# A change to a kernel

A Trainium2 kernel in Tile. Each change is traced through the code before it is run; then its result is given, and at the end why.

## The inputs

From the reference program:

~~~python
D_MODEL = 1024
BATCH = 1
SEQ = 128
DEPTH = 1
DEC_BATCH = 1
DEC_SEQ = 512
PAST_LEN = 256
GRID_W = 64
D_MIX = D_MODEL
D_A = D_MIX // 2
D_B = D_MIX - D_A
H_A = 4
H_B = 4
DV_A = D_A // H_A
DK_A = DV_A // 2
DV_B = D_B // H_B
DK_B = DV_B // 2
R_ALPHA = 16
TAU_GLA = 16.0
CONV_K = 3
CHUNK = 64
D_FF = 4 * D_MODEL
EPS = 1e-6
SPLIT_SIZES = (H_A * DK_A, H_A * DK_A, D_A, D_A, 2 * R_ALPHA,
               H_B * DK_B, H_B * DK_B, D_B, D_B, 4 * H_B)
D_IN = sum(SPLIT_SIZES)
kernel_name = "hybrid_gla_mlstm_diffusion_step"
_drawn_inputs = setup_inputs
def setup_inputs(seed: int = 0) -> dict:
    key = jax.random.key(seed)
    ks = jax.random.split(key, 24)
    f32 = jnp.float32
    def nrm(k, shape, scale):
        return jax.random.normal(k, shape, f32) * scale
    gate_offset = jnp.array([0.0, 3.0, 0.0, 3.0], f32)[None, :, None]
    return {
        "x_prompt": nrm(ks[0], (BATCH, SEQ, D_MODEL), 1.0),
        "x_sample": nrm(ks[1], (DEC_BATCH, DEC_SEQ, D_MODEL), 1.0),
        "c": nrm(ks[2], (DEC_BATCH, D_MODEL), 1.0),
        "state_gla": nrm(ks[3], (DEC_BATCH, DEPTH, 2, H_A, DK_A, DV_A), 0.5),
        "state_mlstm_C": nrm(ks[4], (DEC_BATCH, DEPTH, 2, H_B, DK_B, DV_B), 0.5),
        "state_mlstm_n": jnp.abs(nrm(ks[5], (DEC_BATCH, DEPTH, 2, H_B, DK_B), 0.5)),
        "state_mlstm_m": nrm(ks[6], (DEC_BATCH, DEPTH, 2, H_B), 0.5),
        "c_ctx": nrm(ks[7], (D_MODEL,), 1.0),
        "w_ada": nrm(ks[8], (DEPTH, D_MODEL, 6 * D_MODEL), 0.5 * D_MODEL ** -0.5),
        "b_ada": nrm(ks[9], (DEPTH, 6 * D_MODEL), 0.02),
        "norm1_w": 1.0 + nrm(ks[10], (DEPTH, D_MODEL), 0.02),
        "norm2_w": 1.0 + nrm(ks[11], (DEPTH, D_MODEL), 0.02),
        "w_in": nrm(ks[12], (DEPTH, D_MODEL, D_IN), D_MODEL ** -0.5),
        "w_alpha2": nrm(ks[13], (DEPTH, 2, R_ALPHA, H_A * DK_A), R_ALPHA ** -0.5),
        "b_alpha": nrm(ks[14], (DEPTH, 2, H_A * DK_A), 0.1),
        "b_mgate": gate_offset + nrm(ks[15], (DEPTH, 4, H_B), 0.1),
        "conv_w": nrm(ks[16], (DEPTH, CONV_K, CONV_K, 2 * H_B * DK_B), 1.0 / CONV_K),
        "gnorm_a_w": 1.0 + nrm(ks[17], (DEPTH, D_A), 0.02),
        "gnorm_b_w": 1.0 + nrm(ks[18], (DEPTH, D_B), 0.02),
        "w_out": nrm(ks[19], (DEPTH, D_MIX, D_MODEL), D_MIX ** -0.5),
        "w_ff1": nrm(ks[20], (DEPTH, D_MODEL, D_FF), D_MODEL ** -0.5),
        "w_ff2": nrm(ks[21], (DEPTH, D_FF, D_MODEL), D_FF ** -0.5),
        "final_norm_w": 1.0 + nrm(ks[22], (D_MODEL,), 0.02),
    }
def setup_inputs(seed=0):
    import zlib
    import numpy as np
    out = dict(_drawn_inputs(seed))
    spreads = {}
    factors = {'state_gla': 8.0,
     'state_mlstm_C': 8.0,
     'state_mlstm_n': 21.42,
     'state_mlstm_m': 8.0,
     'norm2_w': 6.131,
     'gnorm_a_w': 32.727,
     'gnorm_b_w': 40.258,
     'final_norm_w': 8.044}
    for name, (base, spread) in spreads.items():
        noise = np.random.default_rng([zlib.crc32(name.encode()), seed]).standard_normal(out[name].shape)
        drawn = base * np.exp(spread * noise) if base else spread * noise
        out[name] = __import__('jax').numpy.asarray(drawn.astype(out[name].dtype))
    for name, factor in factors.items():
        out[name] = (out[name] * factor).astype(out[name].dtype)
    return out
~~~

## The kernel

This version passes the check below. Parts that the changes do not touch are left out, as marked.

~~~python
from contextlib import ExitStack
import numpy as np
import concourse.bacc as bacc
import concourse.bass as bass
import concourse.tile as tile
from concourse import mybir
from concourse._compat import with_exitstack
from concourse.bass_utils import run_bass_kernel_spmd
F32 = mybir.dt.float32
F32R = mybir.dt.float32r
BF16 = mybir.dt.bfloat16
U8 = mybir.dt.uint8
AF = mybir.ActivationFunctionType
ALU = mybir.AluOpType
PSUM = bass.MemoryType.PSUM
P = 128
D = 1024
NT = 5
T = NT * P
KT = D // P
EPS = 1e-6
SPANS = ((0, 384), (384, 640))
HALF = 320
HE = HALF + 2
CONDS = ((0, 0, P), (1, P, T))
GW = 64
AHEAD = 2
ROWS = 8
NEG = -1.0e30
MAIN_SET = "natural_log_exp_and_others"
CB_COND, CB_N1, CB_N2, CB_BAL, CB_CONV, CB_GN, CB_BIG, CB_BFG, CB_M0, CB_BA, CB_FN, CB_SC, CB_W = 0, 256, 264, 272, 276, 312, 320, 321, 322, 323, 371, 379, 381
KB_ID, KB_LM, KB_W = 0, 128, 320
def const_blob():
    k = np.zeros((P, KB_W), np.float32)
    k[:, KB_ID:KB_ID + P] = np.eye(P)
    s32 = (np.arange(P) % 32)[:, None]
    t32 = np.arange(32)[None, :]
    for i, m in enumerate((1, 2, 4, 8, 16)):
        k[:, KB_LM + 32 * i:KB_LM + 32 * (i + 1)] = (s32 // (2 * m) == t32 // (2 * m)) & (s32 // m != t32 // m)
    k[:, KB_LM + 160:KB_LM + 192] = s32 == t32
    return k
@with_exitstack
def hybrid_step(ctx: ExitStack, tc: tile.TileContext, I, O):
# ... lines 44 to 46 left out
    tt = dve.tensor_tensor
    stt = dve.scalar_tensor_tensor
    mm = nc.tensor.matmul
    dramp = ctx.enter_context(tc.tile_pool(name="dramp", bufs=1, space=bass.MemoryType.DRAM))
    const = ctx.enter_context(tc.tile_pool(name="const", bufs=1))
    hp = ctx.enter_context(tc.tile_pool(name="hp", bufs=1))
    stp = ctx.enter_context(tc.tile_pool(name="stp", bufs=2))
    whp = ctx.enter_context(tc.tile_pool(name="whp", bufs=3))
    wlp = ctx.enter_context(tc.tile_pool(name="wlp", bufs=3))
    sm = ctx.enter_context(tc.tile_pool(name="sm", bufs=4))
    pm = ctx.enter_context(tc.tile_pool(name="pm", bufs=3, space=PSUM))
    pxx = ExitStack()
    pools = {"px": pxx.enter_context(tc.tile_pool(name="pxs", bufs=3, space=PSUM, reuse_waits="tile"))}
    def bank(name):
        return pm.tile([P, 512], F32, tag="mm", name=name)
    def xbank(name):
        return pools["px"].tile([P, 512], F32, tag="mx", name=name)
    order = mybir.DependencyInfo(mybir.DependencyClass.NoSync, mybir.DependencyReason.DATA)
    tables = {"set": None, "users": []}
    def behind(late, early):
        tc.add_manual_dep(late, early.name, order, reason="issue order")
    def act(out, in_, func, **kw):
        ins = nc.scalar.activation(out, in_, func, **kw)
        if func in (AF.Exp, AF.Ln, AF.Silu, AF.Sigmoid):
            behind(ins.ins, tables["set"])
            tables["users"].append(ins.ins)
        return ins
    def act_set(name):
        ins = nc.scalar.preload_act_table_set(name).ins
        for u in tables["users"]:
            behind(ins, u)
        tables["set"], tables["users"] = ins, []
    def load(out, src):
        tc.keep_in_program_order(nc.sync.dma_start(out=out, in_=src))
    act_set("silu_and_others")
    cb = const.tile([P, CB_W], F32, name="cb")
    kb = const.tile([P, KB_W], F32, name="kb")
    ident = kb[:, KB_ID:KB_ID + P]
    def split_l(dst, src, hi, eng=None):
        return (eng or dve).tensor_tensor(out=dst, in0=src, in1=hi.bitcast(F32), op=ALU.subtract)
    wpools = [(whp, wlp)]
# ... lines 88 to 94 left out
    def fetch():
        src, scale = todo.pop(0)
        st = stp.tile([P, 1024], F32, tag="st", name="st")
# ... lines 98 to 100 left out
        wh = hp_.tile([P, 1024], F32R, tag="wh", name="wh")
        wl = lp_.tile([P, 1024], F32R, tag="wl", name="wl")
# ... lines 103 to 113 left out
    def weights():
        with tc.high_priority():
            while todo and len(ready) <= AHEAD:
                fetch()
        return ready.pop(0)
    def three(out, ah, al, bh, bl, start, stop, skip=False):
        mm(out, lhsT=ah, rhs=bh, start=start, stop=False, skip_group_check=skip)
        mm(out, lhsT=ah, rhs=bl, start=False, stop=False, skip_group_check=skip)
        mm(out, lhsT=al, rhs=bh, start=False, stop=stop, skip_group_check=skip)
    def rstd(ss, n, width, name):
        v = sm.tile([P, width], F32, tag="rs_v%d" % width, name=name + "_v")
        ts(out=v, in0=ss, scalar1=1.0 / n, scalar2=EPS, op0=ALU.mult, op1=ALU.add)
        r = sm.tile([P, width], F32, tag="rs_r%d" % width, name=name + "_r")
        act(r, v, AF.Ln)
        act(r, r, AF.Exp, scale=-0.5)
        t = sm.tile([P, width], F32, tag="rs_t%d" % width, name=name + "_t")
        tt(out=t, in0=r, in1=r, op=ALU.mult)
        stt(out=t, in0=t, scalar=-0.5, in1=v, op0=ALU.mult, op1=ALU.mult)
        stt(out=r, in0=t, scalar=1.5, in1=r, op0=ALU.add, op1=ALU.mult)
        return r
    def sum_mm(ps, parts, lo, hi, start=True, stop=True):
        for i, a in enumerate(parts):
            mm(ps[:, 0:hi - lo], lhsT=ones, rhs=a[:, lo:hi], start=start and i == 0, stop=stop and i == len(parts) - 1)
    def rstd_all(ps, r, v, t, lo, hi):
        n = hi - lo
        s = slice(lo, hi)
        act(r[:, s], ps[:, 0:n], AF.Ln, scale=1.0 / D, bias=eps)
        ts(out=v[:, s], in0=ps[:, 0:n], scalar1=1.0 / D, scalar2=EPS, op0=ALU.mult, op1=ALU.add)
        act(r[:, s], r[:, s], AF.Exp, scale=-0.5)
        tt(out=t[:, s], in0=r[:, s], in1=r[:, s], op=ALU.mult)
        stt(out=t[:, s], in0=t[:, s], scalar=-0.5, in1=v[:, s], op0=ALU.mult, op1=ALU.mult)
        stt(out=r[:, s], in0=t[:, s], scalar=1.5, in1=r[:, s], op0=ALU.add, op1=ALU.mult)
    eps = const.tile([P, 1], F32, name="eps")
    nc.gpsimd.memset(eps, EPS)
    ones = const.tile([P, P], F32, name="ones")
    nc.gpsimd.memset(ones, 1.0)
    twos = const.tile([P, 32], F32, name="twos")
    nc.gpsimd.memset(twos, 2.0)
    wz = const.tile([P, 512], BF16, name="wz")
    nc.gpsimd.memset(wz, 0.0)
    hH = hp.tile([P, KT, T + 2], F32R, name="hH")
    hL = hp.tile([P, KT, T + 2], F32R, name="hL")
    AB = const.tile([P, 6, KT, 2], F32, name="AB")
    SH1, SC1, G1, SH2, SC2, G2 = range(6)
    sc = const.tile([P, KT, 32], F32, name="sc")
    su = ExitStack()
    sup = su.enter_context(tc.tile_pool(name="sup", bufs=1, reuse_waits="tile"))
    wx = sup.tile([P, KT, 48], F32, name="wx")
    xT = sup.tile([P, KT, T], F32, name="xT")
# ... lines 163 to 168 left out
    wal0 = sup.tile([96, 512], F32, name="wal0")
    wal = const.tile([96, 512], F32R, name="wal")
# ... lines 171 to 173 left out
    b1c = const.tile([P, 2, KT], F32, name="b1c")
# ... lines 175 to 177 left out
    for k in range(KT):
        jk = sup.tile([P, T], F32, tag="jk", bufs=4, name="jk")
# ... lines 180 to 183 left out
    r1 = sup.tile([P, T], F32, name="r1")
    v1 = sup.tile([P, T], F32, name="v1")
    sqt = sup.tile([P, T], F32, name="sqt")
    def modulate(src, k):
        tmp = sup.tile([P, T], F32, tag="mt", bufs=2, name="mt")
        for cnd, lo, hi in CONDS:
            a, b = AB[:, SC1, k, cnd:cnd + 1], AB[:, SH1, k, cnd:cnd + 1]
            stt(out=tmp[:, lo:hi], in0=src[:, lo:hi], scalar=a, in1=r1[:, lo:hi], op0=ALU.mult, op1=ALU.mult)
            act(hH[:, k, lo:hi], tmp[:, lo:hi], AF.Identity, bias=b)
            stt(out=hL[:, k, lo:hi], in0=tmp[:, lo:hi], scalar=b, in1=hH[:, k, lo:hi].bitcast(F32),
                op0=ALU.add, op1=ALU.subtract)
    def ada_mm(pa, rnd, sts, n=512):
        m = 1024 // n
        for i in range(4):
            mm(pa[32 * i:32 * i + 32, 0:n], lhsT=sc[:, 4 * rnd + i, :],
               rhs=sts[i // m][:, n * (i % m):n * (i % m) + n], start=(rnd == 0), stop=(rnd == 1))
# ... lines 200 to 202 left out
        pt = xbank("adat")
# ... lines 204 to 209 left out
            def bc(ap):
                return ap[:, k].unsqueeze(2).to_broadcast([P, n, 2])
# ... lines 212 to 219 left out
    def feat_banks(name):
        a, b, c_ = bank(name + "a"), bank(name + "b"), bank(name + "c")
        return ((a[:, 0:384], c_[:, 0:256]), (b[:, 0:384], c_[:, 256:512]))
    def feat_flags(k, f, hf):
        return k == 0 and (hf == 0 or f == 0), k == KT - 1 and (hf == 0 or f == 1)
    wxs = sup.tile([P, KT, 112], F32R, name="wxs")
    nc.gpsimd.memset(wxs.bitcast(F32), 0.0)
    b0 = feat_banks("b0")
    bx = [pools["px"].tile([P, 512], F32, tag="bx%d" % i, bufs=1, name="bx%d" % i) for i in range(2)]
    w0 = []
    def ada_first(k):
        sts = []
        for r in range(2):
            st = sup.tile([P, 1024], F32, tag="sta", bufs=8, name="sta")
# ... lines 234 to 239 left out
        if k % 2 == 0:
            q = k // 2
            st0 = sup.tile([P, 512], F32, tag="st0", bufs=2, name="st0")
            s = slice(512 * (q % 2), 512 * (q % 2) + 512)
            load(st0, I["win0"][0, q // 2, :, s])
            if q % 2 == 0:
                w0.append((whp.tile([P, 1024], F32R, tag="wh", name="wh0"),
                           wlp.tile([P, 1024], F32R, tag="wl", name="wl0")))
# ... lines 248 to 253 left out
    def ada_first_cols(k, pa):
        ada_cols(pa, ((SH1, k, 1), (SC1, k, 1)), sup.tile([P, 256], F32, tag="mr", bufs=2, name="mr"))
    def first_mm(k):
        wh0, wl0 = w0[k // 4]
        for i, (w, h) in enumerate(((wh0, hH), (wl0, hH), (wh0, hL))):
            for f in range(2):
                o = (k % 4) * 256 + f * P
                for hf, (lo, hi) in enumerate(SPANS):
                    first, last = feat_flags(k, f, hf)
                    mm(b0[f][hf], lhsT=w[:, o:o + P], rhs=h[:, k, lo:hi], start=first and i == 0, stop=last and i == 2)
    def keep_warm(n):
        for i in range(n):
            mm(bx[0], lhsT=wz[:, 0:P], rhs=wz, start=True, stop=True)
    def extra_mm(k):
        for hf, (lo, hi) in enumerate(SPANS):
            for hl in (0, 1) if k == 0 else (1, 0):
                m = 48 if hl else 112
                mm(bx[hf][0:m, 0:hi - lo], lhsT=wxs[:, k, 0:m], rhs=(hH, hL)[hl][:, k, lo:hi],
                   start=k == 0 and not hl, stop=k == KT - 1 and not hl)
# ... lines 273 to 278 left out
        for hf, (lo, hi) in enumerate(SPANS):
            rstd_all(sps[hf], r1, v1, sqt, lo, hi)
        pas = {}
        def ada_next(*ks):
            for k in ks:
                if k < KT:
                    pas[k] = ada_first(k)
# ... lines 286 to 304 left out
    def evac_qk(pair, p, both=False):
        for f in range(2):
            for hf, (lo, hi) in enumerate(SPANS):
                o, w = zqk[:, p, 1 - f, lo:hi], 0.125 if f == 0 else 1.0
                if both and hf == 1:
                    ts(out=o, in0=pair[f][hf], scalar1=w, scalar2=None, op0=ALU.mult)
                else:
                    act(o, pair[f][hf], AF.Copy, scale=w)
# ... lines 313 to 318 left out
    keep = keep_st.enter_context(tc.tile_pool(name="keep", bufs=1, side="right", reuse_waits="tile"))
    big = mix.enter_context(tc.tile_pool(name="big", bufs=1, reuse_waits="tile"))
    t2p = mix.enter_context(tc.tile_pool(name="t2p", bufs=8, reuse_waits="tile"))
    def t2(name, n=512, dt=F32):
        return t2p.tile([P, n], dt, tag="t2", name=name)
    zqk = keep.tile([P, 2, 2, T], F32, tag="P1", name="zqk")
    igT = big.tile([P, T], F32, tag="igT", name="igT")
    lfT = big.tile([P, T], F32, tag="lfT", name="lfT")
    for t_ in (igT, lfT):
        nc.gpsimd.memset(t_, 0.0)
    gr = big.tile([48, T], F32, tag="gr", name="gr")
    ras = big.tile([96, T], F32R, tag="E", bufs=3, name="ras")
    for hf, (lo, hi) in enumerate(SPANS):
        n = hi - lo
        act(gr[:, lo:hi], bx[hf][64:112, 0:n], AF.Copy)
        tt(out=gr[:, lo:hi], in0=bx[hf][0:48, 0:n], in1=gr[:, lo:hi], op=ALU.add)
# ... lines 335 to 340 left out
    pools["px"] = pxx.enter_context(tc.tile_pool(name="px", bufs=4, space=PSUM, reuse_waits="tile"))
    pools["ada"] = pxx.enter_context(tc.tile_pool(name="pada", bufs=1, space=PSUM, reuse_waits="tile"))
# ... lines 343 to 345 left out
    def ada_steps():
        for b in range(4):
            pa = pools["ada"].tile([P, 512], F32, tag="ada", name="ada2")
            for rnd in range(2):
                with tc.high_priority():
                    sts = []
                    for kk in range(2):
                        st = stp.tile([P, 1024], F32, tag="sta", name="sta2")
# ... lines 354 to 361 left out
    def h_part(k, lo, hi):
        return hH[:, k, lo:hi], hL[:, k, lo:hi]
# ... lines 364 to 395 left out
    def proj_tok(dst, mixin=False, halves=(0, 1)):
        for hf in halves:
            proj_half("pt",
                      lambda c, n, a: act(dst[:, c:c + n, 256 * hf:256 * hf + 256], a, AF.Copy), mixin)
    rm = big.tile([P, T], F32, tag="rm", name="rm")
    nc.gpsimd.memset(rm, 1.0)
    nc.gpsimd.memset(rm.rearrange("p (c t) -> p c t", t=P)[:, :, 0:1], 0.0)
    lmask = const.tile([P, 6, 32], U8, name="lmask")
    dve.tensor_copy(lmask, kb[:, KB_LM:KB_LM + 192].rearrange("p (i t) -> p i t", t=32))
    bg = keep.tile([P, 2, 2, T], F32, tag="P3", name="bg")
    SA = big.tile([P, NT, 4, P], F32, tag="P4", name="SA")
    va = keep.tile([P, NT, 512], F32, tag="P2", name="va")
    def etile(name, dt=F32):
        return big.tile([P, 2, T], dt, tag="E", bufs=3, name=name)
    def chunks(ap):
        return ap.rearrange("p (c t) -> p c t", t=P)
    ebl = const.tile([P, 4, NT], F32, name="ebl")
# ... lines 413 to 425 left out
        tt(out=bg[:, p], in0=bg[:, p], in1=ua, op=ALU.subtract)
# ... lines 427 to 438 left out
        tt(out=e1[:, 0, :], in0=e1[:, 0, :], in1=Q0, op=ALU.mult)
        x1 = etile("x1")[:, 0, :]
        x1v, kv, qv = (a.rearrange("p (n j) -> p n j", j=2) for a in (x1, K0, e1[:, 0, :]))
        tt(out=x1v, in0=kv[:, :, ::-1], in1=qv, op=ALU.mult)
# ... lines 443 to 457 left out
    def diag_scores(Kx, Qx, name):
        out = []
        for h2 in range(2):
            ps = xbank(name)
            r = slice(64 * h2, 64 * h2 + 64)
            for c in range(NT):
                for b in range(4):
                    s = slice(c * P + 32 * b, c * P + 32 * b + 32)
                    mm(ps[32 * b:32 * b + 32, c * 32:c * 32 + 32], lhsT=Kx[r, s], rhs=Qx[r, s],
                       start=True, stop=True)
            out.append(ps[:, 0:160].rearrange("p (c t) -> p c t", t=32))
        return out
    def merge(p, i, ps):
        for h2 in range(2):
            dve.copy_predicated(sds[p][:, h2], lmask[:, i:i + 1, :].to_broadcast([P, NT, 32]), ps[h2])
# ... lines 473 to 475 left out
        def halves(ap):
            return ap.rearrange("p (n h m) -> p n h m", h=2, m=m)
# ... lines 478 to 480 left out
        tt(out=ek[:, :, 0, :], in0=rf, in1=fv[:, :, 0, :], op=ALU.subtract)
        tt(out=ek[:, :, 1, :], in0=rb, in1=bv[:, :, 1, :], op=ALU.subtract)
        tt(out=eq[:, :, 0, :], in0=bv[:, :, 0, :], in1=rb, op=ALU.subtract)
        tt(out=eq[:, :, 1, :], in0=fv[:, :, 1, :], in1=rf, op=ALU.subtract)
        act(e, e, AF.Exp, scale=1.0 / 16.0)
        tt(out=e, in0=e, in1=zqk[:, p], op=ALU.mult)
# ... lines 487 to 538 left out
        tt(out=e, in0=e, in1=zqk[:, p, 0:1, :].to_broadcast([P, 2, T]), op=ALU.mult)
# ... lines 540 to 546 left out
    def stile(name):
        return big.tile([P, 4, 129], F32, tag="S", bufs=4, name=name)
    def step_chunks(j):
        return (0, 0) if j < 0 else (1 + j, 4 - j)
    S = [None] + [stile("S%d" % c) for c in range(1, NT)]
# ... lines 552 to 581 left out
    def head_norm(views, ss_name):
        ss = sm.tile([P, 4], F32, tag="hss", name=ss_name)
        jk = t2("hjk")
        for h in range(4):
            act(jk[:, h * P:(h + 1) * P], views[h], AF.Square, accum_out=ss[:, h:h + 1])
        return rstd(ss, P, 4, ss_name)
    def gla_out(c):
        po = [xbank("oa%d" % i) for i in range(2)]
        tk = slice(c * P, (c + 1) * P)
        for p in range(2):
            o = [t_[:, p * P:(p + 1) * P] for t_ in po]
            for h2 in range(2):
                h = 2 * p + h2
                mm(o[h2], lhsT=SA[:, c, h, :], rhs=va[:, c, h * P:(h + 1) * P], start=True, stop=(c == 0))
                if c > 0:
                    mm(o[h2], lhsT=bg[:, p, h2, tk], rhs=S[c][:, h, 0:P], start=False, stop=True)
        return [po[h % 2][:, (h // 2) * P:(h // 2 + 1) * P] for h in range(4)]
# ... lines 599 to 603 left out
    gdr = dramp.tile([2, 2, 4, T], F32, name="gdr")
    R = slice(0, 36)
    er = etile("er")
    lx = er[:, 0, :]
    FT = er[:, 1, :]
# ... lines 609 to 617 left out
    tt(out=lfT[R], in0=lfT[R], in1=lx[R], op=ALU.subtract)
# ... lines 619 to 621 left out
        def dirv(ap, lo, hi):
            return ap[r, lo:hi] if z == 0 else ap[r, lo:hi][:, ::-1]
# ... lines 624 to 632 left out
    mp = const.tile([P, NT], F32, name="mp")
# ... lines 634 to 642 left out
    tt(out=igT[R], in0=igT[R], in1=FT[R], op=ALU.subtract)
    tt(out=FT[R], in0=FT[R], in1=mT[R], op=ALU.subtract)
    tt(out=chunks(lfT[R]), in0=chunks(FT[R]), in1=mp[R].unsqueeze(2).to_broadcast([36, NT, P]), op=ALU.add)
# ... lines 646 to 650 left out
        tt(out=chunks(t4[64 + 32 * z:64 + 32 * z + 4]), in0=chunks(igT[r]),
           in1=chunks(FT[r])[:, :, col:col + 1].to_broadcast([4, NT, P]), op=ALU.add)
# ... lines 653 to 664 left out
    cin = big.tile([P, 4, T], F32, tag="P5", name="cin")
    cout = big.tile([P, 4, T], F32, tag="P4", name="cout")
    for fh in range(2):
        def evac_c(acc):
            for f in range(2):
                for hf, (lo, hi) in enumerate(SPANS):
                    act(cin[:, 2 * fh + f, lo:hi], acc[f][hf], AF.Copy)
        proj_feat("cf", evac_c, True)
    for f in range(4):
        def wtap(dy, dx):
            i = CB_CONV + 9 * f + 3 * (dy + 1) + dx + 1
            return cb[:, i:i + 1]
# ... lines 677 to 695 left out
    vb = keep.tile([P, NT, 4, 129], F32, tag="P6", name="vb")
    nc.gpsimd.memset(vb[:, :, :, P:P + 1], 1.0)
    for hf in range(2):
        def evac_v(c, n, a):
            for i in range(n):
                act(vb[:, c + i, 2 * hf:2 * hf + 2, 0:P], a[:, i, :].rearrange("p (h v) -> p h v", v=P), AF.Copy)
# ... lines 702 to 705 left out
    ew = const.tile([P, NT, 100], F32, name="ew")
# ... lines 707 to 710 left out
    acol = const.tile([P, NT, 36], F32, name="acol")
    act(acol, pta[:, 0:180].rearrange("p (c w) -> p c w", w=36), AF.Copy)
    qw = big.tile([P, 2, 2, 512], F32, tag="P5", name="qw")
    abl = const.tile([P, 2, 2, 4], F32, name="abl")
# ... lines 715 to 720 left out
    C = [stile("C0")]
# ... lines 722 to 758 left out
    zga = keep.tile([P, NT, 512], F32, tag="P1", name="zga")
    pxx.close()
    pxx = ExitStack()
    psc = pxx.enter_context(tc.tile_pool(name="psc", bufs=2, space=PSUM, reuse_waits="tile"))
    pno = pxx.enter_context(tc.tile_pool(name="pno", bufs=3, space=PSUM, reuse_waits="tile"))
    zob = keep.tile([P, NT, 512], F32, tag="P3", name="zob")
    def mls_scores(c):
# ... lines 766 to 780 left out
        pq = [psc.tile([P, 512], F32, tag="sc", name="pq") for h2 in range(2)]
# ... lines 782 to 790 left out
    def mls_out(c, sbs):
        nb = etile("nb").rearrange("p z t -> p (z t)")[:, 0:1032].rearrange("p (z h v) -> p z h v", z=2, v=129)
        rows = [slice(0, 64), slice(64, P)]
        for z in range(2):
            pn = [pno.tile([P, 512], F32, tag="pn", name="pn") for h2 in range(2)]
# ... lines 796 to 806 left out
        den = sm.tile([P, 2, 4], F32, tag="den", name="den")
        dv = nb[:, :, :, P]
        stt(out=den, in0=dv, scalar=-1.0, in1=dv, op0=ALU.mult, op1=ALU.max)
        tt(out=den, in0=den, in1=ew[:, c, 0:64].rearrange("p (z w) -> p z w", w=32)[:, :, 0:4], op=ALU.max)
        dve.reciprocal(den, den)
        tt(out=nb[:, :, :, 0:P], in0=nb[:, :, :, 0:P], in1=den.unsqueeze(3).to_broadcast([P, 2, 4, P]), op=ALU.mult)
        hs = t2("hs")
        tt(out=hs.rearrange("p (h v) -> p h v", v=P), in0=nb[:, 0, :, 0:P], in1=nb[:, 1, :, 0:P], op=ALU.add)
# ... lines 815 to 825 left out
    def ob_half(hf):
        s = slice(256 * hf, 256 * hf + 256)
        proj_half("ob", lambda c, n, a: act(zob[:, c:c + n, s], a, AF.Sigmoid if hf else AF.Copy))
    ob_half(0)
    pxx.close()
    pools["px"] = ctx.enter_context(tc.tile_pool(name="px2", bufs=5, space=PSUM, reuse_waits="tile"))
    mix.close()
    ffp = ctx.enter_context(tc.tile_pool(name="ffp", bufs=1, reuse_waits="tile"))
    xr = ffp.tile([P, KT, T], F32, tag="X", name="xr")
    for k in range(KT):
        nc.scalar.dma_start(out=xr[:, k, :], in_=I["xT"][k])
    opst = ctx.enter_context(ExitStack())
    opp = opst.enter_context(tc.tile_pool(name="opp", bufs=1, reuse_waits="tile"))
    va4 = va.rearrange("p c (h v) -> p c h v", v=P)
    zga4 = zga.rearrange("p c (h v) -> p c h v", v=P)
    zob4 = zob.rearrange("p c (h v) -> p c h v", v=P)
    outs = [tuple(opp.tile([P, 4, T], F32R, name="oa" + n) for n in "HL")]
    def gate_out(src, gate, out, c, h0, n):
        v = src[:, c, h0:h0 + n, 0:P]
        tt(out=v, in0=v, in1=gate[:, c, h0:h0 + n], op=ALU.mult)
        pt = xbank("oT")
        for i in range(n):
            nc.tensor.transpose(pt[:, i * P:(i + 1) * P], v[:, i, :], ident)
        t_ = pt[:, 0:P * n].rearrange("p (i t) -> p i t", t=P)
        oh_, ol_ = (o[:, h0:h0 + n, c * P:(c + 1) * P] for o in out)
        act(oh_, t_, AF.Copy)
        split_l(ol_, t_, oh_)
    def silu_rows(cr):
        nc.scalar.dma_start(out=cr[:, 0:2, :], in_=I["crep"].unsqueeze(0).to_broadcast([P, 2, D]))
        for n in range(2):
            act(cr[:, 2, :], cr[:, n, :], AF.Sigmoid)
            nc.gpsimd.tensor_tensor(out=cr[:, n, :], in0=cr[:, n, :], in1=cr[:, 2, :], op=ALU.mult)
        return cr
    def ada_dot(g, ft, after=None):
        st = stp.tile([P, 1024], F32, tag="sta", name="stg")
        nc.gpsimd.dma_start(out=st, in_=I["adag"][0 if g == SH2 else 1, ft])
        for n in range(2):
            a = AB[:, g, ft, n:n + 1]
            i = stt(out=junk if g == G2 else cr[:, 2, :], in0=st, scalar=1.0, in1=cr[:, n, :], op0=ALU.mult, op1=ALU.mult, accum_out=a)
            if after is not None:
                behind(i.ins, after)
            tt(out=a, in0=a, in1=cb[:, CB_BA + 8 * g + ft:CB_BA + 8 * g + ft + 1], op=ALU.add)
# ... lines 868 to 872 left out
    outs.append(tuple(keep.tile([P, 4, T], F32R, tag=t, name="ob" + t) for t in ("P2", "P1")))
    for hf in range(2):
# ... lines 875 to 881 left out
    cr = silu_rows(opp.tile([P, 3, 1024], F32, name="cr"))
    act_set(MAIN_SET)
    crd = dramp.tile([2, D], F32, name="crd")
    nc.gpsimd.dma_start(out=crd.unsqueeze(0), in_=cr[0:1, 0:2, :])
    def o_part(k, lo, hi):
        return tuple(t_[:, k % 4, lo:hi] for t_ in outs[k // 4])
    def pieces(lo, hi):
        return [(c, max(a, lo), min(b, hi)) for c, a, b in CONDS if max(a, lo) < min(b, hi)]
    sq2 = ffp.tile([P, T + 4], F32, name="sq2")
    def square_add(acc, src, k, lo, hi):
        if k == 0:
            act(acc[:, lo:hi], src[:, lo:hi], AF.Square)
        else:
            jk = ffp.tile([P, T], F32, tag="u", bufs=2, name="jk2")
            act(jk[:, lo:hi], src[:, lo:hi], AF.Square)
            tt(out=acc[:, lo:hi], in0=acc[:, lo:hi], in1=jk[:, lo:hi], op=ALU.add)
    hf = [keep.tile([P, 4, T + 2], F32, tag=t, name="hf" + t) for t in ("P3", "P6")]
# ... lines 899 to 901 left out
    for b in range(4):
        def evac_o(acc):
            for f in range(2):
                k = 2 * b + f
                for hf, (lo, hi) in enumerate(SPANS):
                    for c, p0, p1 in pieces(lo, hi):
                        stt(out=xr[:, k, p0:p1], in0=acc[f][hf][:, p0 - lo:p1 - lo], scalar=AB[:, G1, k, c:c + 1],
                            in1=xr[:, k, p0:p1], op0=ALU.mult, op1=ALU.add)
        proj_feat("wo", evac_o, part=o_part)
        for f in range(2):
# ... lines 912 to 914 left out
            for c, p0, p1 in CONDS:
                act(hk[:, p0:p1], xr[:, k, p0:p1], AF.Copy, scale=AB[:, SC2, k, c:c + 1])
            n = HALF if k < 4 else T
            act(hH[:, k, 0:n], hk[:, 0:n], AF.Copy)
            split_l(hL[:, k, 0:n], hk[:, 0:n], hH[:, k, 0:n])
    r2 = ffp.tile([P, T], F32, name="r2")
    v2 = ffp.tile([P, T + 4], F32, name="v2")
    for lo, hi in SPANS:
        ps = xbank("ssq")
        sum_mm(ps, (sq2,), lo, hi)
        rstd_all(ps, r2, v2, sq2, lo, hi)
    opst.close()
    tp = ctx.enter_context(tc.tile_pool(name="tp", bufs=1, reuse_waits="tile"))
    tH = tp.tile([P, 2, 3, 4, HE], F32R, tag="T", name="tHL")
    tH, tL = tH[:, 0], tH[:, 1]
    tq = ExitStack()
    tqp = tq.enter_context(tc.tile_pool(name="tqp", bufs=2, reuse_waits="tile"))
    lo, up = slice(0, HALF), slice(HALF, T + 2)
    act(hH[:, 4:8, T:T + 2], hf[1][:, :, T:T + 2], AF.Copy)
    split_l(hL[:, 4:8, T:T + 2], hf[1][:, :, T:T + 2], hH[:, 4:8, T:T + 2])
    def comb(name):
        return tqp.tile([P, 4, HE], F32, tag="t", name=name)
    def store(t_, h, l, n=HE):
        act(h, t_[:, :, 0:n], AF.Copy)
        split_l(l, t_[:, :, 0:n], h)
    t1 = comb("t1")
    tt(out=t1[:, :, lo], in0=hf[0][:, :, HALF:T], in1=hf[0][:, :, lo], op=ALU.subtract)
    dve.tensor_copy(t1[:, :, HALF:HE], hf[0][:, :, T:T + 2])
    store(t1, hH[:, 0:4, up], hL[:, 0:4, up])
    t2_ = comb("t2_")
    tt(out=t2_, in0=hf[1][:, :, up], in1=t1, op=ALU.subtract)
    store(t2_, tH[:, 0], tL[:, 0])
    t3 = comb("t3")
    tt(out=t3, in0=hf[1][:, :, up], in1=hf[0][:, :, up], op=ALU.subtract)
    store(t3, tH[:, 1], tL[:, 1])
    t4_ = comb("t4_")
    tt(out=t4_[:, :, lo], in0=hf[1][:, :, lo], in1=t2_[:, :, lo], op=ALU.subtract)
    store(t4_, tH[:, 2, :, lo], tL[:, 2, :, lo], HALF)
# ... lines 953 to 955 left out
    T1 = (hH[:, 0:4, up], hL[:, 0:4, up])
    T2, T3, T4 = ((tH[:, i], tL[:, i]) for i in range(3))
    T4 = tuple(t[:, :, lo] for t in T4)
    tq.close()
    keep_st.close()
    ff = ctx.enter_context(tc.tile_pool(name="ff", bufs=1, reuse_waits="tile"))
    assert not todo and not ready
    issued = []
    def in_order(ins):
        if issued:
            behind(ins.ins, issued[-1])
        issued.append(ins.ins)
    def direct(p):
        with tc.high_priority():
            wh = whp.tile([P, 1024], F32R, tag="wh", name="wh")
            wl = wlp.tile([P, 1024], F32R, tag="wl", name="wl")
            in_order(nc.gpsimd.dma_start(out=wh, in_=I["wff1"][p]))
            act(wl, wh.bitcast(F32), AF.Copy, scale=-1.0)
            in_order(nc.gpsimd.dma_start(out=wl, in_=I["wff1"][p], accum_op=ALU.add))
        w = [(wh[:, 512 * i:512 * i + 512], wl[:, 512 * i:512 * i + 512]) for i in range(2)]
        return {"A11": w[0], "A12": w[1]}
    def combined(p):
        with tc.high_priority():
            s1 = stp.tile([P, 1024], F32, tag="st", name="s1")
            load(s1, I["wff1"][p])
            s2 = stp.tile([P, 1024], F32, tag="st", name="s2")
            load(s2, I["wff1"][p + 16])
            a, b = slice(0, 512), slice(512, 1024)
            s3 = stp.tile([P, 1024], F32, tag="sta", name="s3")[:, 0:512]
            tt(out=s3, in0=s1[:, a], in1=s2[:, a], op=ALU.subtract)
            tt(out=s2[:, a], in0=s2[:, a], in1=s2[:, b], op=ALU.add)
            tt(out=s1[:, a], in0=s2[:, a], in1=s1[:, a], op=ALU.subtract)
            tt(out=s1[:, b], in0=s1[:, b], in1=s1[:, a], op=ALU.subtract)
            out = {}
            for name, src in (("S2", s1[:, a]), ("S1", s2[:, a]), ("S3", s3), ("A22", s2[:, b]), ("S4", s1[:, b])):
                h = ff.tile([P, 512], F32R, tag=name + "h", name=name + "h")
                l = ff.tile([P, 512], F32R, tag=name + "l", name=name + "l")
                act(h, src, AF.Copy)
                split_l(l, src, h)
                out[name] = (h, l)
        return out
    def second(p):
        out = []
        with tc.high_priority():
            for f in (p, p + 16):
                st = stp.tile([P, 1024], F32, tag="st", name="st2")
                load(st, I["wff2"][f])
                wh = whp.tile([P, 1024], F32R, tag="wh", name="wh")
                wl = wlp.tile([P, 1024], F32R, tag="wl", name="wl")
                act(wh, st, AF.Copy)
                split_l(wl, st, wh)
                out.append((wh, wl))
        return out
    def prod(ps, A, B, start):
        n = B[0].shape[2]
        for k in range(4):
            s = slice(k * P, (k + 1) * P)
            three(ps[:, 0:n], A[0][:, s], A[1][:, s], B[0][:, k, :], B[1][:, k, :], start and k == 0, k == 3, skip=True)
    us = [sq2[:, 0:HE], sq2[:, HE:2 * HE], ff.tile([P, HE], F32, name="u3")]
    for t_ in us:
        dve.memset(t_[:, HALF:HE], 0.0)
    m2, m3 = v2[:, 0:HE], v2[:, HE:2 * HE]
    splits = []
    def head(p, w):
        a = xbank("pa") if p < 3 else bank("pa")
        u = us[p % 3]
        prod(a, w["A11"], B11, True)
        act(u[:, lo], a[:, lo], AF.Copy)
        return a, u
    def finish(z, p, f, m):
        for c, p0, p1 in CONDS:
            act(z[:, p0:p1], z[:, p0:p1], AF.Relu, bias=m[:, HALF + c:HALF + c + 1])
        act(z, z, AF.Square)
        g = ff.tile([P, 2, T], F32R, tag="g", bufs=4, name="g")
        act(g[:, 0], z, AF.Copy)
        splits.append(split_l(g[:, 1], z, g[:, 0]).ins)
        return g[:, 0], g[:, 1]
    def ff1(p, w, early=None):
        a, u = early or head(p, w)
        z0 = ffp.tile([P, T], F32, tag="u", bufs=2, name="z0")
        z1 = ffp.tile([P, T], F32, tag="u", bufs=2, name="z1")
        b = (xbank if p < 3 else bank)("pb")
        c = (xbank if p < 1 else bank)("pc")
        if early:
            tt(out=z0[:, lo], in0=a[:, lo], in1=r2[:, lo], op=ALU.mult)
        first = [(b, "S2", T2), (c, "S1", T1)]
        for ps, s, t_ in (first[::-1] if p == 0 else first):
            prod(ps, w[s], t_, True)
        tt(out=m2, in0=b[:, 0:HE], in1=u, op=ALU.add)
        prod(b, w["S3"], T3, False)
        tt(out=m3, in0=b[:, 0:HE], in1=u, op=ALU.add)
        tt(out=m3, in0=c[:, 0:HE], in1=m3, op=ALU.add)
        if not early:
            prod(a, w["A12"], B21, False)
            tt(out=z0[:, lo], in0=a[:, lo], in1=r2[:, lo], op=ALU.mult)
        prod(c, w["S4"], B22, False)
        tt(out=m2, in0=c[:, 0:HE], in1=m2, op=ALU.add)
        tt(out=z0[:, HALF:T], in0=m2[:, lo], in1=r2[:, HALF:T], op=ALU.mult)
        g0 = finish(z0, p, p, m2)
        prod(b, w["A22"], T4, False)
        tt(out=z1[:, HALF:T], in0=m3[:, lo], in1=r2[:, HALF:T], op=ALU.mult)
        tt(out=z1[:, lo], in0=b[:, lo], in1=u[:, lo], op=ALU.add)
        tt(out=z1[:, lo], in0=z1[:, lo], in1=r2[:, lo], op=ALU.mult)
        g1 = finish(z1, p, p + 16, m3)
        return g0, g1
    cr = ff.tile([P, 2560], F32, tag="rows", name="cr")
    junk = cr[:, 2048:2560].bitcast(BF16)
    cr = cr[:, 0:2048].rearrange("p (n k) -> p n k", k=D)
    nc.scalar.dma_start(out=cr, in_=crd.unsqueeze(0).to_broadcast([P, 2, D]))
    xtd = dramp.tile([NT, P, D], F32, name="xtd")
    def to_tokens(c):
        for q in range(2):
            pt = xbank("xT")
            for i in range(4):
                nc.tensor.transpose(pt[:, i * P:(i + 1) * P], xr[:, 4 * q + i, c * P:(c + 1) * P], ident)
            t_ = ffp.tile([P, T], F32, tag="u", bufs=2, name="xq")[:, 0:512]
            act(t_, pt, AF.Copy)
            nc.sync.dma_start(out=xtd[c, :, 512 * q:512 * q + 512], in_=t_)
    def g2_rows():
        rows = ff.tile([P, 2, 1024], F32, tag="rows", name="g2r")
        for n in range(2):
            for q in range(2):
                pt = xbank("g2")
                gb = ffp.tile([P, T], F32, tag="u", bufs=2, name="gb")
                for i in range(4):
                    s = slice(i * P, (i + 1) * P)
                    ts(out=gb[:, s], in0=ones, scalar1=AB[:, G2, 4 * q + i, n:n + 1], scalar2=None, op0=ALU.mult)
                    nc.tensor.transpose(pt[:, s], gb[:, s], ident)
                act(rows[:, n, 512 * q:512 * q + 512], pt, AF.Copy)
        return rows
    def cond(c):
        return 0 if c == 0 else 1
    def ff2(g, gs, w, evac):
        for c in range(NT):
            for n in range(2):
                s = slice(512 * n, 512 * n + 512)
                ps = xbank("ff2")
                for k in range(2):
                    three(ps, gs[k][0][:, c * P:(c + 1) * P], gs[k][1][:, c * P:(c + 1) * P],
                          w[k][0][:, s], w[k][1][:, s], k == 0, k == 1)
                evac(c, n, s, ps)
    def acc_y(g):
        def ev(c, n, s, ps):
            if g == 0:
                act(y[:, c, s], ps, AF.Copy)
            else:
                tt(out=y[:, c, s], in0=ps, in1=y[:, c, s], op=ALU.add)
            if g == 14:
                tt(out=y[:, c, s], in0=y[:, c, s], in1=rows[:, cond(c), s], op=ALU.mult)
                tt(out=xt[:, c, s], in0=y[:, c, s], in1=xt[:, c, s], op=ALU.add)
        return ev
    sums = {}
    def last(c, n, s, ps):
        t_ = ffp.tile([P, T], F32, tag="u", bufs=2, name="yg")[:, 0:512]
        tt(out=t_, in0=ps, in1=rows[:, cond(c), s], op=ALU.mult)
        tt(out=xt[:, c, s], in0=t_, in1=xt[:, c, s], op=ALU.add)
        if n == 0:
            sums[c] = sm.tile([P, 3], F32, tag="ss3", name="ss3")
        ss = sums[c]
        act(t_, xt[:, c, s], AF.Square, accum_out=ss[:, n:n + 1])
        if n == 0:
            return
        tt(out=ss[:, 2:3], in0=ss[:, 0:1], in1=ss[:, 1:2], op=ALU.add)
        r = rstd(ss[:, 2:3], D, 1, "r3")
        for i in range(2):
            h = slice(512 * i, 512 * i + 512)
            stt(out=xt[:, c, h], in0=xt[:, c, h], scalar=r[:, 0:1], in1=late[:, NT, h], op0=ALU.mult, op1=ALU.mult)
            (nc.scalar if i else nc.sync).dma_start(out=O["out_y"][c, :, h], in_=xt[:, c, h])
    heads = {}
    for p in range(3):
        w = direct(p)
        a, u = head(p, w)
        prod(a, w["A12"], B21, False)
        heads[p] = (a, u)
    w1 = combined(0)
    g = {0: ff1(0, w1, heads[0])}
    for c in range(NT):
        to_tokens(c)
    y = ffp.tile([P, NT, D], F32, tag="X", name="y")
    for p in range(1, 17):
        if p < 16:
            w1 = combined(p)
            if p >= 3:
                w1.update(direct(p))
            g[p] = ff1(p, w1, heads.get(p))
            if 4 <= p < 12:
                ada_dot(G2, p - 4, splits[-1])
            if p == 13:
                rows = g2_rows()
            if p == 15:
                late = tp.tile([P, NT + 1, D], F32, tag="T", name="late")
                xt = late[:, 0:NT, :]
                nc.scalar.dma_start(out=late[:, NT, :], in_=I["fnw"].to_broadcast([P, D]))
                for c in range(NT):
                    nc.sync.dma_start(out=xt[:, c, :], in_=xtd[c])
        w2 = second(p - 1)
        ff2(p - 1, g.pop(p - 1), w2, acc_y(p - 1) if p < 16 else last)
def lay_out(x_prompt, x_sample, c, state_gla, state_mlstm_C, state_mlstm_n, state_mlstm_m, c_ctx, w_ada, b_ada,
# ... lines 1154 to 1156 left out
    def col(v):
        return np.asarray(v, f).reshape(-1, P).T
    a = {}
    xs = np.concatenate([np.asarray(x_prompt, f).reshape(-1, D), np.asarray(x_sample, f).reshape(-1, D)])
    a["xT"] = np.ascontiguousarray(xs.T).reshape(KT, P, T)
    a["fnw"] = np.asarray(final_norm_w, f).reshape(1, D)
    cb = np.zeros((P, CB_W), f)
    cond = np.zeros((P, KT, 32), f)
# ... lines 1165 to 1205 left out
    a["walpha"] = np.tile(wal.reshape(32, 512), (3, 1))
# ... lines 1207 to 1212 left out
    a["wout"] = np.ascontiguousarray(wo.transpose(3, 0, 2, 1, 4)).reshape(4, 2, P, 1024)
    w1 = np.asarray(w_ff1, f).reshape(KT, P, 32, P)
    a["wff1"] = np.ascontiguousarray(w1.transpose(2, 1, 0, 3)).reshape(32, P, 1024)
    a["wff2"] = np.asarray(w_ff2, f).reshape(32, P, 1024)
    return a
OUTS = {"out_y": (NT, P, D), "out_2": (P, 512), "out_3": (P, 4, 129), "out_5": (2, 4)}
def kernel(**inputs):
    arrays = lay_out(**inputs)
    nc = bacc.Bacc("TRN2", target_bir_lowering=False, num_devices=1)
    I = {n: nc.dram_tensor("in_%s_dram" % n, v.shape, mybir.dt.from_np(v.dtype), kind="ExternalInput").ap()
         for n, v in arrays.items()}
    O = {n: nc.dram_tensor("%s_dram" % n, s, F32, kind="ExternalOutput").ap() for n, s in OUTS.items()}
    with tile.TileContext(nc, schedule_with_timeline_sim=True) as tc:
        hybrid_step(tc, I, O)
    r = run_bass_kernel_spmd(nc, [{"in_%s_dram" % n: v for n, v in arrays.items()}], core_ids=[0])
    o = {n: np.asarray(r.results[0]["%s_dram" % n]) for n in OUTS}
    yt = o["out_y"].reshape(T, D)
    gla = o["out_2"].reshape(2, 64, 4, P).transpose(0, 2, 1, 3).reshape(1, 1, 2, 4, 64, P)
    cn = o["out_3"].reshape(P, 2, 2, 129).transpose(1, 2, 0, 3)
# ... lines 1232 to 1236 left out
~~~

## The check

Each version is built for the chip and then run in the instruction-level simulator with its race detector on. The run must end, and the outputs must be finite and agree with the reference within bounds. A version can fail by a data race, a semaphore race, a deadlock, NaN or inf, wrong values, a read of memory that it has not written, or a refusal by the build. The simulator fills memory that was never written with NaN and refuses most reads of bytes that still belong to an earlier tile. Tile gives a tile its slot at its first write; tiles of one tag take their slots in the order in which the code first writes them, while other ready work may be reordered; a deadlock over slots is found when the kernel is built.

## Change 1, to the kernel above

~~~diff
--- before.py
+++ after.py
@@ -927,13 +927,46 @@
     tp = ctx.enter_context(tc.tile_pool(name="tp", bufs=1, reuse_waits="tile"))
     tH = tp.tile([P, 2, 3, 4, HE], F32R, tag="T", name="tHL")
     tH, tL = tH[:, 0], tH[:, 1]
-    tq = ExitStack()
-    tqp = tq.enter_context(tc.tile_pool(name="tqp", bufs=2, reuse_waits="tile"))
     lo, up = slice(0, HALF), slice(HALF, T + 2)
+    sp = ctx.enter_context(tc.tile_pool(name="sp", bufs=1, reuse_waits="tile"))
+    def unit(pool, name, src):
+        h = pool.tile([P, 512], F32R, tag=name + "h", name=name + "h")
+        l = pool.tile([P, 512], F32R, tag=name + "l", name=name + "l")
+        act(h, src, AF.Copy)
+        split_l(l, src, h)
+        return h, l
+    def combined(p, out):
+        with tc.high_priority():
+            s1 = stp.tile([P, 1024], F32, tag="st", name="s1")
+            load(s1, I["wff1"][p])
+            s2 = stp.tile([P, 1024], F32, tag="st", name="s2")
+            load(s2, I["wff1"][p + 16])
+            a, b = slice(0, 512), slice(512, 1024)
+            if p == 0:
+                wh = whp.tile([P, 1024], F32R, tag="wh", name="wh")
+                wl = wlp.tile([P, 1024], F32R, tag="wl", name="wl")
+                act(wh, s1, AF.Copy)
+                split_l(wl, s1, wh)
+                out["A11"], out["A12"] = (wh[:, a], wl[:, a]), (wh[:, b], wl[:, b])
+            s3 = stp.tile([P, 1024], F32, tag="sta", name="s3")[:, 0:512]
+            tt(out=s3, in0=s1[:, a], in1=s2[:, a], op=ALU.subtract)
+            tt(out=s2[:, a], in0=s2[:, a], in1=s2[:, b], op=ALU.add)
+            tt(out=s1[:, a], in0=s2[:, a], in1=s1[:, a], op=ALU.subtract)
+            tt(out=s1[:, b], in0=s1[:, b], in1=s1[:, a], op=ALU.subtract)
+            order_ = [("S2", s1[:, a]), ("S1", s2[:, a]), ("S3", s3)]
+            for name, src in order_:
+                out[name] = unit(sp, name, src)
+        return s2[:, b], s1[:, b]
+    def last_unit(out, src):
+        with tc.high_priority():
+            out["A22"] = unit(ff, "A22", src[0])
+            out["S4"] = unit(ff, "S4", src[1])
+    w0 = {}
+    s4 = combined(0, w0)
     act(hH[:, 4:8, T:T + 2], hf[1][:, :, T:T + 2], AF.Copy)
     split_l(hL[:, 4:8, T:T + 2], hf[1][:, :, T:T + 2], hH[:, 4:8, T:T + 2])
     def comb(name):
-        return tqp.tile([P, 4, HE], F32, tag="t", name=name)
+        return keep.tile([P, 4, HE], F32, tag="P%d" % (1 + int(name[1]) % 2), name=name)
     def store(t_, h, l, n=HE):
         act(h, t_[:, :, 0:n], AF.Copy)
         split_l(l, t_[:, :, 0:n], h)
@@ -947,16 +980,14 @@
     t3 = comb("t3")
     tt(out=t3, in0=hf[1][:, :, up], in1=hf[0][:, :, up], op=ALU.subtract)
     store(t3, tH[:, 1], tL[:, 1])
-    t4_ = comb("t4_")
-    tt(out=t4_[:, :, lo], in0=hf[1][:, :, lo], in1=t2_[:, :, lo], op=ALU.subtract)
-    store(t4_, tH[:, 2, :, lo], tL[:, 2, :, lo], HALF)
+    tt(out=t2_[:, :, lo], in0=hf[1][:, :, lo], in1=t2_[:, :, lo], op=ALU.subtract)
+    store(t2_, tH[:, 2, :, lo], tL[:, 2, :, lo], HALF)
     B11 = (hH[:, 0:4, lo], hL[:, 0:4, lo])
     B21 = (hH[:, 4:8, lo], hL[:, 4:8, lo])
     B22 = (hH[:, 4:8, up], hL[:, 4:8, up])
     T1 = (hH[:, 0:4, up], hL[:, 0:4, up])
     T2, T3, T4 = ((tH[:, i], tL[:, i]) for i in range(3))
     T4 = tuple(t[:, :, lo] for t in T4)
-    tq.close()
     keep_st.close()
     ff = ctx.enter_context(tc.tile_pool(name="ff", bufs=1, reuse_waits="tile"))
     assert not todo and not ready
@@ -974,26 +1005,6 @@
             in_order(nc.gpsimd.dma_start(out=wl, in_=I["wff1"][p], accum_op=ALU.add))
         w = [(wh[:, 512 * i:512 * i + 512], wl[:, 512 * i:512 * i + 512]) for i in range(2)]
         return {"A11": w[0], "A12": w[1]}
-    def combined(p):
-        with tc.high_priority():
-            s1 = stp.tile([P, 1024], F32, tag="st", name="s1")
-            load(s1, I["wff1"][p])
-            s2 = stp.tile([P, 1024], F32, tag="st", name="s2")
-            load(s2, I["wff1"][p + 16])
-            a, b = slice(0, 512), slice(512, 1024)
-            s3 = stp.tile([P, 1024], F32, tag="sta", name="s3")[:, 0:512]
-            tt(out=s3, in0=s1[:, a], in1=s2[:, a], op=ALU.subtract)
-            tt(out=s2[:, a], in0=s2[:, a], in1=s2[:, b], op=ALU.add)
-            tt(out=s1[:, a], in0=s2[:, a], in1=s1[:, a], op=ALU.subtract)
-            tt(out=s1[:, b], in0=s1[:, b], in1=s1[:, a], op=ALU.subtract)
-            out = {}
-            for name, src in (("S2", s1[:, a]), ("S1", s2[:, a]), ("S3", s3), ("A22", s2[:, b]), ("S4", s1[:, b])):
-                h = ff.tile([P, 512], F32R, tag=name + "h", name=name + "h")
-                l = ff.tile([P, 512], F32R, tag=name + "l", name=name + "l")
-                act(h, src, AF.Copy)
-                split_l(l, src, h)
-                out[name] = (h, l)
-        return out
     def second(p):
         out = []
         with tc.high_priority():
@@ -1064,19 +1075,19 @@
     nc.scalar.dma_start(out=cr, in_=crd.unsqueeze(0).to_broadcast([P, 2, D]))
     xtd = dramp.tile([NT, P, D], F32, name="xtd")
     def to_tokens(c):
+        t_ = ff.tile([P, 2, T], F32, tag="g", bufs=4, name="xq").rearrange("p i t -> p (i t)")
         for q in range(2):
             pt = xbank("xT")
             for i in range(4):
                 nc.tensor.transpose(pt[:, i * P:(i + 1) * P], xr[:, 4 * q + i, c * P:(c + 1) * P], ident)
-            t_ = ffp.tile([P, T], F32, tag="u", bufs=2, name="xq")[:, 0:512]
-            act(t_, pt, AF.Copy)
-            nc.sync.dma_start(out=xtd[c, :, 512 * q:512 * q + 512], in_=t_)
+            act(t_[:, 512 * q:512 * q + 512], pt, AF.Copy)
+        nc.sync.dma_start(out=xtd[c], in_=t_[:, 0:D])
     def g2_rows():
         rows = ff.tile([P, 2, 1024], F32, tag="rows", name="g2r")
         for n in range(2):
             for q in range(2):
                 pt = xbank("g2")
-                gb = ffp.tile([P, T], F32, tag="u", bufs=2, name="gb")
+                gb = stp.tile([P, 1024], F32, tag="sta", name="gb")
                 for i in range(4):
                     s = slice(i * P, (i + 1) * P)
                     ts(out=gb[:, s], in0=ones, scalar1=AB[:, G2, 4 * q + i, n:n + 1], scalar2=None, op0=ALU.mult)
@@ -1102,39 +1113,41 @@
                 tt(out=y[:, c, s], in0=ps, in1=y[:, c, s], op=ALU.add)
             if g == 14:
                 tt(out=y[:, c, s], in0=y[:, c, s], in1=rows[:, cond(c), s], op=ALU.mult)
-                tt(out=xt[:, c, s], in0=y[:, c, s], in1=xt[:, c, s], op=ALU.add)
+                if n == 1:
+                    nc.gpsimd.dma_start(out=y[:, c, :], in_=xtd[c], accum_op=ALU.add)
         return ev
     sums = {}
     def last(c, n, s, ps):
         t_ = ffp.tile([P, T], F32, tag="u", bufs=2, name="yg")[:, 0:512]
         tt(out=t_, in0=ps, in1=rows[:, cond(c), s], op=ALU.mult)
-        tt(out=xt[:, c, s], in0=t_, in1=xt[:, c, s], op=ALU.add)
+        tt(out=y[:, c, s], in0=t_, in1=y[:, c, s], op=ALU.add)
         if n == 0:
             sums[c] = sm.tile([P, 3], F32, tag="ss3", name="ss3")
         ss = sums[c]
-        act(t_, xt[:, c, s], AF.Square, accum_out=ss[:, n:n + 1])
+        act(t_, y[:, c, s], AF.Square, accum_out=ss[:, n:n + 1])
         if n == 0:
             return
         tt(out=ss[:, 2:3], in0=ss[:, 0:1], in1=ss[:, 1:2], op=ALU.add)
         r = rstd(ss[:, 2:3], D, 1, "r3")
         for i in range(2):
             h = slice(512 * i, 512 * i + 512)
-            stt(out=xt[:, c, h], in0=xt[:, c, h], scalar=r[:, 0:1], in1=late[:, NT, h], op0=ALU.mult, op1=ALU.mult)
-            (nc.scalar if i else nc.sync).dma_start(out=O["out_y"][c, :, h], in_=xt[:, c, h])
+            stt(out=y[:, c, h], in0=y[:, c, h], scalar=r[:, 0:1], in1=late[:, h], op0=ALU.mult, op1=ALU.mult)
+            (nc.scalar if i else nc.sync).dma_start(out=O["out_y"][c, :, h], in_=y[:, c, h])
     heads = {}
     for p in range(3):
-        w = direct(p)
+        w = direct(p) if p else w0
         a, u = head(p, w)
         prod(a, w["A12"], B21, False)
         heads[p] = (a, u)
-    w1 = combined(0)
-    g = {0: ff1(0, w1, heads[0])}
+    last_unit(w0, s4)
     for c in range(NT):
         to_tokens(c)
+    g = {0: ff1(0, w0, heads[0])}
     y = ffp.tile([P, NT, D], F32, tag="X", name="y")
     for p in range(1, 17):
         if p < 16:
-            w1 = combined(p)
+            w1 = {}
+            last_unit(w1, combined(p, w1))
             if p >= 3:
                 w1.update(direct(p))
             g[p] = ff1(p, w1, heads.get(p))
@@ -1143,11 +1156,8 @@
             if p == 13:
                 rows = g2_rows()
             if p == 15:
-                late = tp.tile([P, NT + 1, D], F32, tag="T", name="late")
-                xt = late[:, 0:NT, :]
-                nc.scalar.dma_start(out=late[:, NT, :], in_=I["fnw"].to_broadcast([P, D]))
-                for c in range(NT):
-                    nc.sync.dma_start(out=xt[:, c, :], in_=xtd[c])
+                late = tp.tile([P, D], F32, tag="T", name="late")
+                nc.scalar.dma_start(out=late, in_=I["fnw"].to_broadcast([P, D]))
         w2 = second(p - 1)
         ff2(p - 1, g.pop(p - 1), w2, acc_y(p - 1) if p < 16 else last)
 def lay_out(x_prompt, x_sample, c, state_gla, state_mlstm_C, state_mlstm_n, state_mlstm_m, c_ctx, w_ada, b_ada,
~~~

### Trace

1. The diff in order.
 - `tqp` goes. Pool `sp` comes (tags S1/S2/S3, h and l), with `unit`, `combined(p, out)` and `last_unit`. `combined(0, w0)` moves ahead of the combs and makes A11/A12 from `s1`.
 - `comb` takes `keep` tags P1/P2. `t4_` is formed inside `t2_`. The old `combined` is removed.
 - `to_tokens` stages in `ff` tag "g" with one DMA per chunk. `gb` takes `stp` tag "sta".
 - At g == 14 an accumulating DMA adds `xtd[c]` into `y`; `last` works on `y`; `late` shrinks to [P, D].
 - `to_tokens` now runs before `ff1(0, ...)`.

2. Names. `last_unit` mentions `ff`, which is bound later. It is first called after the three heads, when `ff` exists. `w0 = {}` rebinds the list that `ada_first` and `first_mm` use; the printed code has no use of them this late. `w0` receives A11, A12, S2, S1, S3 from `combined` and A22, S4 from `last_unit`, which is every key that `head` and `ff1` read.

3. A11/A12 for p = 0. `direct(0)` gave halves 0:512 and 512:1024 of `wff1[0]`. Now `act(wh, s1, AF.Copy)` and `split_l(wl, s1, wh)` give the same halves, hi and residual. Does the in-place change of `s1` corrupt them? Both reads are traced before `tt(out=s1[:, a], ...)`, so Tile records the write-after-read. Later, S4 sits in `s1[:, b]` and A22 in `s2[:, b]`; nothing rewrites them before `last_unit`.

4. Slots of "st" (2). p = 0 holds both until `last_unit(w0, s4)`. Between them `direct(1)`, `direct(2)` and the heads write no "st" tile, and the combs write none. p = 1 takes s1, s2, then `last_unit`, then `second(0)` takes two. For p = 15 and `second(14)` the order is identical. "wh" has 3 slots: p = 0, `direct(1)`, `direct(2)`; then `second(0)` takes two after heads 0 and 1 have ended. No cycle arises.

5. The combs in `keep`. `"P%d" % (1 + int(name[1]) % 2)`: t1 → P2, t2_ → P1, t3 → P2. Each is 4*322*4 = 5152 B in a 10240 B slot. The former tenants are the `outs[1]` tiles, last read by the "wo" projection, which is traced earlier. t3 needs t1's slot: t1 is read by its `store` and by t2_'s subtract, both before t3. t3 reads only `hf`, so no wait runs backwards.

6. `t2_` in place: `tt(out=t2_[:, :, lo], in0=hf[1][:, :, lo], in1=t2_[:, :, lo])`. `store(t2_, tH[:, 0], tL[:, 0])` precedes it, so T2 keeps the old value. Input and output are the same elements at the same index, exact overlap rather than a shifted one. The difference equals the old t4_, and the store takes columns 0:320.

7. Space while `keep` and `sp` are both open, with printed tiles padded to 32 B.
 - const: 1536+1280+32+512+128+1024+384+1024+2048+64+192+96+32+2016+736+64 = 11168.
 - hp: 2*20544 = 41088. stp: 16384. whp and wlp: 24576. sm: nine tags of 128 = 1152. Running total 94368.
 - ffp: 20480+2592+5120+2560+2592 = 33344 → 127712. tp: 30912 → 158624.
 - keep: 10240+10240+10272+10336 = 41088 → 199712. sp: 6*2048 = 12288 → 212000.
 - The Trainium skill's SBUF page gives 224 KiB less 16 KiB, about 208 KiB. It fits by about 800 B on printed tiles.

8. How much can the unseen lines add? The earlier final phase was 158624 plus ff of 20480 (ten halves) + 1312 + 20480 + 10240 = 211136, and it passed. So hidden persistent tiles are at most about 1,700 B. Growth of the peak is 864 B. A hidden total between about 800 and about 1,700 B would break the build; the printed `const` list already covers the gates, masks and columns. The final phase now is 170912 + 8192 + 1312 + 20480 + 10240 = 211136, unchanged. This stays a small open risk.

9. PSUM after the reorder. `px2` has 5 banks; three hold `pa` for p = 0, 1, 2. `to_tokens` makes ten `pt` tiles over the other two, each freed by its `act`. Then `ff1(0)` takes c and b, making five. `pa` of p = 0 is freed inside `ff1(0)`. For p = 1, b follows in `xbank` and c in `bank`. Nothing waits on a later tile.

10. Tag "g", 4 slots of 5120 B. Five staging tiles come first: `act` writes columns 0:512 and 512:1024, the DMA reads 0:1024, all written, inside 1280. The fifth waits for the first's DMA. `g0`, `g1` follow. Held at most: two pairs, as `g.pop(p - 1)` frees one.

11. `gb` as "sta": written and transposed only in 0:512. At p = 13 it precedes `s3` of p = 14, and the last `ada_dot(G2, ...)` was at p = 11. Both users release independently.

12. The accumulating DMA. `nc.gpsimd.dma_start(out=y[:, c, :], in_=xtd[c], accum_op=ALU.add)` is on GpSimd with fp32 both sides, as the Trainium skill's DMA page demands. That page also warns that other access to the same bytes is lost unless waited for. The n = 1 branch issues it after both halves have been multiplied by `rows`: n = 0 in an earlier call, n = 1 one line before. Tile tracks those writes, the `xtd[c]` write from `to_tokens`, and the later `tt(out=y[:, c, s], in0=t_, in1=y[:, c, s])`. Each destination element is named once.

13. Value: rows*(sum of groups 0..14) + x + rows*(group 15), as before. The square, `rstd` and output all read `y`, and `late[:, h]` holds `fnw`. `y` takes tag X after `xr`'s last transpose, which is traced before it. `late` takes tag T after `ff1(15)` last reads T2..T4.

14. `ff` overlays the former `keep` range. `last_unit` writes A22 and S4 there at high priority. Could it land before t3 or `hf` is read? `reuse_waits="tile"` and the traced releases hold it, and those readers wait for nothing in `ff`.

15. Weighing: no wrong value, unwritten byte or slot cycle was found. The riskiest new access is the accumulate into `y`, closed by its place after the `rows` multiply under `n == 1` with tracked dependencies. The residual doubt is the margin of about 800 B of step 7. The forecast is a pass.

Verdict before the run: it passes the check (chance of passing: 82 in 100).

### Result

The version passed the check.

## Why change 1 passed

A near version deadlocked:

~~~text
DeadlockException: Deadlock detected!
Tile late_8377 (needed by I-8378, InstDMACopy from kernel.py::1161) is waiting for a slot of tag 'T' of pool 'tp' (bufs=1); all of that tag's slots are held by tHL_4572.
Tile t4__4616 (needed by I-4617, InstTensorTensor from kernel.py::984) is waiting for a slot of tag 'P1' of pool 'keep' (bufs=1); all of that tag's slots are held by t2__4608.
Tile xT_4748 (needed by I-4749, InstMatmult from kernel.py::1083) is waiting for a slot of tag 'mx' of pool 'px2' (bufs=5); all of that tag's slots are held by pa_4662, pa_4693, xT_4728, xT_4734, xT_4742.
[cut]
~~~

From that version to this one:

~~~diff
--- before.py
+++ after.py
@@ -981,7 +981,6 @@
     tt(out=t3, in0=hf[1][:, :, up], in1=hf[0][:, :, up], op=ALU.subtract)
     store(t3, tH[:, 1], tL[:, 1])
-    t4_ = comb("t4_")
-    tt(out=t4_[:, :, lo], in0=hf[1][:, :, lo], in1=t2_[:, :, lo], op=ALU.subtract)
-    store(t4_, tH[:, 2, :, lo], tL[:, 2, :, lo], HALF)
+    tt(out=t2_[:, :, lo], in0=hf[1][:, :, lo], in1=t2_[:, :, lo], op=ALU.subtract)
+    store(t2_, tH[:, 2, :, lo], tL[:, 2, :, lo], HALF)
     B11 = (hH[:, 0:4, lo], hL[:, 0:4, lo])
     B21 = (hH[:, 4:8, lo], hL[:, 4:8, lo])
~~~

The easiest place to break was the difference that feeds T4. `comb` picks its tag by `1 + int(name[1]) % 2`, so t1 and t3 share P2, and both t2_ and t4_ give P1. The `keep` pool has one buffer per tag. In the near version `t4_ = comb("t4_")` needed P1 at its first write, and that same instruction read `t2_[:, :, lo]`. t2_ cannot be released before its reader runs, and the reader cannot run without the slot. The message says exactly this: t4__4616 waits for tag 'P1', held by t2__4608. The waits of late_8377 and xT_4748 are likely consequences: tHL is not released before T4 has been made and read, and the `xT` banks are copied into tiles of `ff`, which takes over the space of `keep`, still held by t2_.

This version writes the difference into t2_ itself, so no further tile has to take P1 while t2_ is live. `store(t2_, tH[:, 0], tL[:, 0])` comes first in the code, so Tile's tracked dependencies keep T2's value, and the overlap is element for element. In the kernel before the change the `tqp` pool had `bufs=2` under one tag: t4_ could take the slot that t3 gave up after its store, while t2_ stayed live.

The deciding rule, that a tile gets its slot at first write and the old tile must be released, comes from the stated Tile behaviour and the message.

On a chip. No chip run of this version is shown, and a pass in the simulator leaves that open.

The trace in hindsight. The forecast was right. Steps 5 and 6 decided it: step 5 maps t1, t2_ and t3 to P2, P1 and P2 and finds no backward wait, and step 6 shows the in-place subtract reads and writes the same elements after the store. Neither spells out that a separate t4_ would deadlock on P1. No step that the result rests on is false, but step 12 says too much of the DMA page: the page ties an accumulating DMA to GpSimd and does not demand fp32 on both sides. The sums of step 7 recount to 199712, 212000 and a margin of about 800 B, and those of step 8 to 211136 and about 1,700 B. Step 8 rested on left-out tiles and partly guessed that the printed `const` list covers them; the pass settles that space suffices. It also settles the doubts of steps 9 and 10 about slots at build, and the order of the accumulate in step 12 in the simulator only.

To carry over. When temporaries move from a pool with a spare buffer to tags with one buffer each, check for every new tile whether its first write reads the tile that holds its slot. If it does, the build deadlocks, while an exact in-place write after the last reader of the old value does not.
